# A change to a kernel

A Trainium2 kernel in raw Bass. Each change is traced through the code before it is run; then its result is given, and at the end why.

## The inputs

From the reference program:

~~~python
D_MODEL = 1024
BATCH = 1
SEQ = 512
DEPTH = 1
D_MIX = D_MODEL
D_S5 = D_MIX // 2
S5_GROUP = 16
N_S5_GROUPS = D_S5 // S5_GROUP
S5_STATE = 64
D_GDN = D_MIX - D_S5
GDN_HEAD_DIM = 128
N_GDN_HEADS = D_GDN // GDN_HEAD_DIM
CONV_WIDTH = 4
CHUNK = 64
D_IN = D_S5 + 4 * D_GDN + 2 * N_GDN_HEADS
N_EXPERT_GROUPS = 4
EXPERTS_PER_GROUP = 8
N_EXPERTS = N_EXPERT_GROUPS * EXPERTS_PER_GROUP
TOP_K_IN_GROUP = 2
D_EXPERT = D_MODEL // 4
N_MOD = 6
EPS = 1e-6
DEPTH_2 = 2
N_META = 16
BLOCK = 128
PAD = BLOCK - N_META
D_RNN = D_MODEL
LRU_BLOCKS = 8
LRU_BS = D_RNN // LRU_BLOCKS
LRU_C = 8.0
CONV_A = 4
N_Q_HEADS = 16
N_KV_HEADS = 2
HEAD_DIM = 64
Q_PER_KV = N_Q_HEADS // N_KV_HEADS
WINDOW = 128
Q_DIM = N_Q_HEADS * HEAD_DIM
KV_DIM = N_KV_HEADS * HEAD_DIM
EVEN_IN = 2 * D_RNN + Q_DIM + 2 * KV_DIM
EVEN_MIX = D_RNN + Q_DIM
D_SSM = 2 * D_MODEL
SSD_HEADDIM = 64
SSD_HEADS = D_SSM // SSD_HEADDIM
SSD_GROUPS = 8
SSD_HPG = SSD_HEADS // SSD_GROUPS
SSD_STATE = 128
CONV_C = 4
def setup_inputs(seed=0):
    out = dict(first_inputs(seed))
    for name, value in second_inputs(seed + 1).items():
        if name != "x":
            out[name + "_2"] = value
    return out
def setup_inputs(seed=0):
    import zlib
    import numpy as np
    out = dict(_drawn_inputs(seed))
    spreads = {}
    factors = {'norm1_g': 3.403,
     'lam_re': 64.0,
     'log_step': 101.464,
     's5_b_re': 158.568,
     's5_b_im': 150.832,
     's5_c_re': 167.456,
     's5_c_im': 157.536,
     'w_glu': 2.837,
     'b_glu': 64.0,
     'gdn_norm_g': 3.889,
     'l0_lru_b_a_2': 33.578,
     'l0_lru_b_x_2': 8.0,
     'l0_ffn_conv_b_2': 5.375,
     'l1_ssm_conv_b_2': 7.726,
     'l1_ffn_conv_b_2': 8.0,
     'norm2_g': 6.214,
     'lam_im': 35.304}
    for name, (base, spread) in spreads.items():
        noise = np.random.default_rng([zlib.crc32(name.encode()), seed]).standard_normal(out[name].shape)
        drawn = base * np.exp(spread * noise) if base else spread * noise
        out[name] = jnp.asarray(drawn.astype(out[name].dtype))
    for name, factor in factors.items():
        out[name] = (out[name] * factor).astype(out[name].dtype)
    return out
~~~

## The kernel

This version passes the check below. Parts that the changes do not touch are left out, as marked.

~~~python
from contextlib import ExitStack
import numpy as np
import concourse.bass as bass
from concourse import mybir
F32 = mybir.dt.float32
I32 = mybir.dt.int32
U32 = mybir.dt.uint32
ALU = mybir.AluOpType
# ... lines 9 to 15 stand in the diff
META = 16
T2 = SEQ + META
# ... lines 18 to 20 left out
S5_TILES = 16
HEADS = 4
CHUNKS = SEQ // P
LEVELS = 7
EXPERTS = 32
# ... lines 26 to 44 stand in the diff
Q_HEADS = 16
HEAD = 64
Q_TILES = Q_HEADS * HEAD // P
# ... lines 48 to 50 left out
SSD_H = 32
CH2 = [(0, META)] + [(META + P * i, P) for i in range(4)]
WSLOTS = 4
UNIT = 16 * P
# ... lines 55 to 62 left out
U0, Q0, ENDED, _q = {}, {}, [], 0
for _name, _units, _tiles, _ended in STAGES:
    U0[_name], Q0[_name] = len(ENDED), _q
# ... lines 66 to 68 left out
        ENDED += [("tile_done", 2), ("tile_done", 4)]
        for _m in range(_MOD2 // 2):
            ENDED += [("tile_done", 4 + 2 * (_m + 1)), ("mod_done", _MOD1 + 2 * _m + 1), ("mod_done", _MOD1 + 2 * _m + 2)]
    else:
        ENDED += [("tile_done", _q + _ended(_u)) for _u in range(_units)]
# ... lines 74 to 77 left out
DOWN_K = FF // 2
# ... lines 79 to 86 left out
PCOL, _n = {}, 0
for _name, _w in PARAMS:
    PCOL[_name] = _n
# ... lines 90 to 96 stand in the diff
    _n += _w
NCON = _n
FAR = 1e30
def shape_constants():
    out = np.zeros((P, NCON), np.float32)
    def put(name, a):
        out[:, CCOL[name]:CCOL[name] + a.shape[-1]] = a
# ... lines 104 to 118 left out
    put("dist2", np.concatenate([np.full((P, META), float(P), np.float32), far((dist >= 0) & (dist < P), dist)], 1))
# ... lines 120 to 125 stand in the diff
    with ExitStack() as ctx:
        def sb(name, *shape, dt=F32):
            return ctx.enter_context(nc.sbuf_tensor(name, [P, *shape], dt))
        sems = {}
        def sem(name):
            if name not in sems:
                sems[name] = ctx.enter_context(nc.semaphore(name))
            return sems[name]
        h = sb("h", DT, T2)
        u = sb("u", DT, T2)
        ring = sb("ring", WSLOTS, UNIT)
        par = sb("par", NPAR)
        con = sb("con", NCON)
        sq = sb("sq", 2, T2)
        rs = sb("rs", T2)
        tmp = sb("tmp", 2, T2 + 4)
        mod = sb("mod", 48)
        modg = sb("modg", 2 * DT)
        work = sb("work", WORK)
        ps = ctx.enter_context(nc.psum_tensor("ps", [P, 8, 512], F32))
        def at(off, *shape):
            n = int(np.prod(shape))
            v = work[:, off:off + n]
            if len(shape) == 1:
                return v
            names = " ".join(f"d{i}" for i in range(len(shape)))
            return v.rearrange(f"p ({names}) -> p {names}", **{f"d{i}": s for i, s in enumerate(shape)})
        def pcol(name, i=0, n=1):
            return par[:, PCOL[name] + i:PCOL[name] + i + n]
        def ccol(name, i=0, n=1):
            return con[:, CCOL[name] + i:CCOL[name] + i + n]
        ident, ones, upto, eps = ccol("ident", 0, P), ccol("ones", 0, P), ccol("upto", 0, P), ccol("eps")
        def pair(q, half=0, n=512):
            return ps[:, 2 * (q % 2) + half, 0:n]
        def pair2(q):
            return ps[:, 2 * (q % 2):2 * (q % 2) + 2, 0:HALF]
# ... lines 162 to 168 stand in the diff
        F1 = 12288
        us5 = at(F1, NS5, SEQ)
# ... lines 171 to 178 left out
        tabt = [at(F1 + 9728 + 512 * n, SEQ) for n in range(2)]
        f5 = [at(F1 + 10752 + 512 * n, SEQ) for n in range(2)]
# ... lines 181 to 187 stand in the diff
        beta, gate, csum, gtot, ecs, etail, egt, bcs, sp1, sp2, sp3, sp4 = [
            at(WORK - 64 - 16 * (n + 1), CHUNKS * HEADS) for n in range(12)]
# ... lines 190 to 201 left out
        state = [at(F1 + 16384, HEADS, P), at(6144, HEADS, P)]
# ... lines 203 to 235 stand in the diff
        v_fm = at(13728, T2)
# ... lines 237 to 266 left out
        def _(sp):
            def load_unit(n, slot, waits=True):
                if waits:
                    name, count = ENDED[n - WSLOTS]
                    sp.wait_ge(sem(name), count)
                sp.dma_start(ring[:, slot, :], a["stream"][n]).then_inc(sem(f"unit_loaded{slot}"), 16)
            def stream_first(stage):
                n0, units = U0[stage], dict((s[0], s[1]) for s in STAGES)[stage]
                for n in range(n0, n0 + min(WSLOTS, units)):
                    load_unit(n, n % WSLOTS, n >= WSLOTS)
            def stream_rest(stage):
                n0, units = U0[stage] + WSLOTS, dict((s[0], s[1]) for s in STAGES)[stage] - WSLOTS
                trips = max(units, 0) // WSLOTS
                if trips > 1 and stage != "in1":
                    per = ENDED[n0][1] - ENDED[n0 - WSLOTS][1]
                    with sp.Fori(0, trips) as i:
                        for j in range(WSLOTS):
                            slot = (n0 + j) % WSLOTS
                            sp.wait_ge(sem("tile_done"), i * per + ENDED[n0 + j - WSLOTS][1])
# ... lines 286 to 291 left out
            sp.dma_start(par[:, :], a["params"]).then_inc(sem("inputs_loaded"), 16)
            sp.dma_start(con[:, :], a["consts"]).then_inc(sem("inputs_loaded"), 16)
            sp.dma_start(h[:, :, META:T2], a["x_fm"]).then_inc(sem("inputs_loaded"), 16)
            sp.dma_start(s5w, a["s5"]).then_inc(sem("inputs_loaded"), 16)
# ... lines 296 to 338 stand in the diff
                stream_rest(stage)
            for k in range(DT):
# ... lines 341 to 347 stand in the diff
                pe.wait_ge(sem(f"unit_loaded{n % WSLOTS}"), 16 * (n // WSLOTS + 1))
            def out_tile(q, n, b0, rhs, ncols, free, normed=None):
                pe.wait_ge(sem("tile_read"), free)
                if ncols <= 512:
                    parts = [(0, 0, ncols)]
                else:
                    parts = [(0, 0, ncols // 2), (1, ncols // 2, ncols // 2)]
# ... lines 355 to 361 left out
                m.then_inc(sem("tile_done"), 1)
# ... lines 363 to 371 left out
            pe.wait_ge(sem("inputs_loaded"), INPUTS)
# ... lines 373 to 393 stand in the diff
                n = n0 + t // 2 if t < NS5 else IN1_UNIT[t - NS5]
# ... lines 395 to 404 left out
            def s5_in(j):
# ... lines 406 to 409 left out
                lo = 32 * (j % 4)
# ... lines 411 to 414 left out
            def s5_out(j):
# ... lines 416 to 418 left out
                lo = 32 * (j % 4)
# ... lines 420 to 423 left out
            for j in range(S5_TILES):
                in1(NS5 + j)
                s5_in(j)
                if j == 0:
                    pe.wait_ge(sem("mod_read"), 1)
                mod_unit(MOD2_UNIT[j], 2 * j, 32, 3)
                if j >= 8:
# ... lines 431 to 433 left out
                    pe.matmul(ps[:, 1, 0:SEQ], ones, sq[:, j % 2, 0:SEQ], start=True, stop=True
                              ).then_inc(sem("squares_used"), 1)
# ... lines 436 to 442 stand in the diff
                out_tile(Q0["glu"] + t, U0["glu"], 4 * t, [y5[:, k, :] for k in range(NS5)], SEQ, Q0["glu"] + t + 1)
# ... lines 444 to 450 left out
            for c in range(CHUNKS):
# ... lines 452 to 454 left out
                bank = 4 + 2 * (c % 2)
# ... lines 456 to 459 left out
                m.then_inc(sem("turned"), 1)
# ... lines 461 to 540 left out
                out_tile(Q0["out1"] + t, U0["out1"] + t // 2, 8 * (t % 2), [mix[:, k, :] for k in range(DT)], SEQ,
                         Q0["out1"] + t + 1)
# ... lines 543 to 552 left out
                        pe.wait_ge(sem("xtok_read"), 2 * c + s - 1)
# ... lines 554 to 557 left out
            for c in range(CHUNKS):
                for j in range(c + 1):
                    pe.matmul(ps[:, 1, 32 * c:32 * c + 32], ones if j < c else ccol("strict", 0, P), r32[5][:, j, :],
                              start=(j == 0), stop=(j == c))
# ... lines 562 to 567 stand in the diff
                if s:
# ... lines 569 to 571 left out
                m.then_inc(sem("xt_done"), 1)
            def gate_up(s):
                p = s % 2
                pe.wait_ge(sem("xt_read"), s + 1)
                for n in (2 * s, 2 * s + 1):
# ... lines 577 to 589 stand in the diff
                pe.wait_ge(sem("hidden_ready"), s + 1)
# ... lines 591 to 595 left out
            def down(s):
# ... lines 597 to 603 stand in the diff
                    for k in range(2):
# ... lines 605 to 611 stand in the diff
            gate_up(0)
# ... lines 613 to 620 left out
            pe.wait_ge(sem("moe_ready"), CHUNKS)
# ... lines 622 to 634 left out
                out_tile(q0 + t, n0 + t // 2, 8 * (t % 2), u2, T2, q0 + t + 1, None if t else 3 * DT)
# ... lines 636 to 642 stand in the diff
# ... lines 643 to 660 left out
            ATT = [(c, hp) for c in range(len(CH2)) for hp in range(Q_TILES)]
            def scores(n):
                c, hp = ATT[n]
                lo, cnt = CH2[c]
                if n >= 2:
                    pe.wait_ge(sem("scores_read"), n - 1)
                for e in range(2):
                    rows = slice(64 * e, 64 * e + 64)
# ... lines 669 to 679 left out
            def turn(n):
                c, hp = ATT[n]
# ... lines 682 to 692 left out
            def attend(n):
                c, hp = ATT[n]
                cnt = CH2[c][1]
                pe.wait_ge(sem("prob_turned_read"), n + 1)
# ... lines 697 to 705 stand in the diff
# ... lines 706 to 746 left out
                    m.then_inc(sem("tile_done"), 1)
# ... lines 748 to 830 left out
        def _(act):
# ... lines 832 to 838 left out
            def norm_root(n, ncols, banks=None):
# ... lines 840 to 845 left out
                else:
# ... lines 847 to 863 stand in the diff
# ... lines 864 to 866 left out
                act.activation(rs[:, 0:SEQ], ps[:, 1, 0:SEQ], ACT.Sqrt, bias=eps).then_inc(sem("l2_read"), 1)
            q0 = Q0["in1"]
            for t in range(NS5):
                act.wait_ge(sem("tile_done"), q0 + t + 1)
                act.activation(us5[:, t, :], pair(q0 + t), ACT.Copy).then_inc(sem("tile_read"), 1)
            for j in range(16):
                q = q0 + NS5 + j
                act.wait_ge(sem("tile_done"), q + 1)
# ... lines 875 to 885 left out
                if j >= 8:
                    act.wait_ge(sem("silu_qkv"), j - 7)
                    act.wait_ge(sem("squares_used"), j - 1)
                    act.activation(sq[:, j % 2, 0:SEQ], qkv[:, j - 8, :], ACT.Square).then_inc(sem("squares_ready"), 1)
                    if j > 8:
# ... lines 891 to 897 stand in the diff
            act.wait_ge(sem("softplus_arg"), 1)
            act.activation(sp2, sp2, ACT.Exp).then_inc(sem("softplus_exp"), 1)
            act.wait_ge(sem("softplus_one"), 1)
            act.activation(sp3, sp3, ACT.Ln)
            act.activation(sp4[:, 0:HEADS], pcol("a_log", 0, HEADS), ACT.Exp).then_inc(sem("softplus_ln"), 1)
# ... lines 903 to 906 left out
                act.wait_ge(sem("tile_done"), Q0["glu"] + t + 1)
# ... lines 908 to 939 left out
            for c in range(CHUNKS):
# ... lines 941 to 943 left out
                act.activation(o_gdn[:, :, c * P:(c + 1) * P], ps[:, 6, :].rearrange("p (h n) -> p h n", h=HEADS),
                               ACT.Copy).then_inc(sem("o_read"), 1)
# ... lines 946 to 950 left out
            for c in range(CHUNKS):
                for s in range(2):
# ... lines 953 to 958 stand in the diff
            act.activation(r1[6], r1[6], ACT.Exp).then_inc(sem("choice_exp"), 1)
            def rows_out_of_psum(s):
                act.wait_ge(sem("xt_done"), s + 1)
                if s >= 2:
                    act.wait_ge(sem("gu_done"), s - 1)
                act.activation(xbt[s % 2].rearrange("p k n -> p (k n)").rearrange("p (s n) -> p s n", s=2), ps[:, 2:4, :],
                               ACT.Copy).then_inc(sem("xt_read"), 1)
            def gate_silu(s):
                act.wait_ge(sem("gu_done"), s + 1)
# ... lines 968 to 976 stand in the diff
            for s in range(len(MSTEPS)):
                if s + 1 < len(MSTEPS):
# ... lines 979 to 985 stand in the diff
# ... lines 986 to 991 left out
            def tile_copy(q, out, func=ACT.Copy, scale=1.0):
                act.wait_ge(sem("tile_done"), q + 1)
# ... lines 994 to 1030 left out
            ATT = [(c, hp) for c in range(len(CH2)) for hp in range(Q_TILES)]
# ... lines 1032 to 1062 left out
                    act.wait_ge(sem("tile_done"), q + 1)
# ... lines 1064 to 1074 left out
                            act.wait_ge(sem("tile_done"), i * 4 + (q0 + 2 * j + e + 1))
# ... lines 1076 to 1089 left out
                    act.wait_ge(sem("tile_done"), i * 2 + (q0 + j + 1))
# ... lines 1091 to 1095 left out
                act.wait_ge(sem("tile_done"), t + (q0 + 1))
# ... lines 1097 to 1150 left out
        def _(dve):
            def ts(out, x, s1, s2, op0, op1=None):
                return dve.tensor_scalar(out, x, s1, s2, op0, op1) if op1 is not None else dve.tensor_scalar(out, x, s1, None, op0)
            def tt(out, x, y, op):
                return dve.tensor_tensor(out, x, y, op)
            def stt(out, x, s, y, op0, op1):
                return dve.scalar_tensor_tensor(out=out, in0=x, scalar=s, in1=y, op0=op0, op1=op1)
# ... lines 1158 to 1183 left out
            def log1p_args(x, m, e):
                ts(m, x, 0.0, None, hi_)
# ... lines 1186 to 1200 stand in the diff
            ts(S(2), S(1), INV_2PI, ROUND, mul, add)
# ... lines 1202 to 1210 left out
            dve.drain()
# ... lines 1212 to 1218 stand in the diff
            tt(S(17), li, li, mul)
# ... lines 1220 to 1236 left out
            for n, (p_, q_) in enumerate(((13, 14), (14, 13))):
# ... lines 1238 to 1243 left out
                else:
                    tt(t1, t1, t2, add)
                    dve.drain()
# ... lines 1247 to 1253 stand in the diff
            norm_apply(0, lambda k: modg[:, k:k + 1], lambda k: h[:, k, META:T2], lambda k: u[:, k, 0:SEQ], SEQ,
# ... lines 1255 to 1325 left out
            head_normed(7)
# ... lines 1327 to 1333 stand in the diff
            ch = lambda x: x.rearrange("p (c h) -> p c h", c=CHUNKS)
# ... lines 1335 to 1377 left out
                dve.wait_ge(sem("turned"), c + 1)
# ... lines 1379 to 1392 left out
            dve.wait_ge(sem("turned"), CHUNKS)
# ... lines 1394 to 1399 left out
            for v in range(LEVELS):
                for c in range(CHUNKS):
# ... lines 1402 to 1404 left out
# ... lines 1405 to 1411 stand in the diff
                dve.reciprocal(rs[:, 0:SEQ], rs[:, 0:SEQ])
# ... lines 1413 to 1433 left out
                dve.wait_ge(sem("tile_done"), Q0["out1"] + t + 1)
# ... lines 1435 to 1484 left out
            dve.wait_ge(sem("places_done"), 1)
# ... lines 1486 to 1510 left out
            tt(r32[0], r32[0], e32[0].unsqueeze(1).broadcast_to([P, CHUNKS, EXPERTS]), mul)
# ... lines 1512 to 1517 stand in the diff
            dve.drain()
# ... lines 1519 to 1526 stand in the diff
                    dve.wait_ge(sem("ht_done"), s - 1)
                tt(h_b[:, s % 2, :], silu_b[:, s % 2, :], ps[:, s % 2, D_EXPERT:], mul).then_inc(sem("hidden_ready"), 1)
            def hidden_out_of_psum(s):
                dve.wait_ge(sem("ht_done"), s + 1)
                if s:
                    dve.wait_ge(sem("dn_done"), s)
                dve.tensor_copy(ht_b, ps[:, 4, 0:2 * P].rearrange("p (k n) -> p k n", k=2)).then_inc(sem("ht_read"), 1)
            def rows_ready(s):
                dve.wait_ge(sem("dn_done"), s + 1)
                if s >= 2:
                    dve.wait_ge(sem(f"rows_stored{s % 2}"), 16 * (s // 2))
                dve.tensor_copy(yb[s % 2].rearrange("p (s n) -> p s n", s=2), ps[:, 5:7, :]).then_inc(sem("dn_read"), 1)
# ... lines 1539 to 1560 left out
            dve.drain()
# ... lines 1562 to 1571 stand in the diff
                    ).then_inc(sem("moe_added"), 1)
# ... lines 1573 to 1602 left out
            ATT = [(c, hp) for c in range(len(CH2)) for hp in range(Q_TILES)]
# ... lines 1604 to 1769 left out
        def _(pool):
# ... lines 1771 to 1788 left out
            for v in range(LEVELS):
                mask = ccol("levels", v * P, P).unsqueeze(1).broadcast_to([P, HEADS, P])
                for c in range(CHUNKS):
                    if v == 0:
                        pool.wait_ge(sem("a_ready"), c + 1)
# ... lines 1794 to 1823 stand in the diff
# ... lines 1824 to 1848 left out
    w0 = a["l0_w_in_2"]
    q0 = 2 * LRU * P
    kv = q0 + Q_TILES * P
    kdup = [w0[:, kv + HEAD * h:kv + HEAD * (h + 1)] for h in (0, 0, 1, 1)]
    w0 = np.concatenate([w0[:, :kv], *kdup, w0[:, kv + P:kv + 2 * P]], 1)
# ... lines 1854 to 1856 left out
    parts = [ada[:128], in1[:32], *mixed,
             _blocks(a["w_glu"][0]), _blocks(a["w_out"][0]),
             _pad(_blocks(w0, order0)), _blocks(a["l0_w_out_2"]),
             _blocks(a["l0_ffn_w_up_2"], pairs), _down(a["l0_ffn_w_down_2"]),
             _blocks(np.ascontiguousarray(a["l1_w_in_2"][:, :48 * P])), _blocks(a["l1_w_out_2"]),
             _blocks(a["l1_ffn_w_up_2"], pairs), _down(a["l1_ffn_w_down_2"])]
# ... lines 1863 to 1868 left out
    return np.concatenate([_columns(t) for t in w], 1)
def _params(a):
    pairs = np.array([t for i in range(FF) for t in (i, FF + i)])
    rows = lambda v: np.broadcast_to(np.asarray(v).reshape(1, -1), (P, np.asarray(v).size))
# ... lines 1873 to 1892 left out
    return np.concatenate([values[name] for name, _ in PARAMS], 1)
# ... lines 1894 to 1936 left out
~~~

## The check

Each version is built for the chip and then run in the instruction-level simulator with its race detector on. The run must end, and the outputs must be finite and agree with the reference within bounds. A version can fail by a data race, a semaphore race, a deadlock, NaN or inf, wrong values, a read of memory that it has not written, or a refusal by the build. The simulator fills memory that was never written with NaN and refuses most reads of bytes that still belong to an earlier tile.

## Change 1, to the kernel above

~~~diff
--- before.py
+++ after.py
@@ -9,7 +9,7 @@
 ACT = mybir.ActivationFunctionType
 AX = mybir.AxisListType.X
 P = 128
-WORK = 29990
+WORK = 30720
 D = 1024
 DT = D // P
 SEQ = 512
@@ -26,19 +26,24 @@
 GROUPS = 4
 D_EXPERT = 256
 MROWS = 64
-MSLOTS = 5
 OVER = 16
-MSTEPS = [kind for _ in range(8) for kind in (0, 0, 1)]
-MBASE, MEXPERTS = [], []
+MSTEPS = [0, 0, 0, 0] + 6 * [1, 0, 0] + [1, 1]
+MSLOTS = 6
+MPAIR, MWHICH, MSLOT, MBEFORE, MLOADS = [], [], [], [], []
 for _s, _over in enumerate(MSTEPS):
     _n = MSTEPS[:_s].count(_over)
-    MBASE.append(EXPERTS * MROWS + P * _n if _over else P * _n)
-    MEXPERTS.append((2 * _n, 2 * _n + 1))
-MROWS_ALL = EXPERTS * MROWS + OVER * MROWS
-def moe_slot(n):
-    return n % MSLOTS
-def moe_loads(n):
-    return sum(1 for m in range(n + 1) if m % MSLOTS == n % MSLOTS and not MSTEPS[m // 2])
+    MPAIR.append(EXPERTS // 2 + _n if _over else _n)
+    for _e in range(2):
+        _m = 2 * _n + _e
+        if _over:
+            _slot = 4 + _m % 2 if _m < 14 else _m - 12
+        else:
+            _slot = _m if _m < 6 else (_m - 6) % 4
+        MBEFORE.append(max([_i // 2 for _i, _t in enumerate(MSLOT) if _t == _slot], default=None))
+        MWHICH.append(_m)
+        MSLOT.append(_slot)
+        MLOADS.append(sum(1 for _i, _t in enumerate(MSLOT) if _t == _slot and not MSTEPS[_i // 2]))
+NOWHERE = 4096
 CONV_C = 4
 CONV_F = 3
 LRU = 8
@@ -90,7 +95,8 @@
     _n += _w
 NPAR = _n
 CONSTS = [("ident", P), ("ones", P), ("upto", P), ("levels", LEVELS * P), ("dist1", META + P), ("dist2", META + 2 * P),
-          ("dist0", META), ("strict", P), ("grp_rank", GROUPS), ("exp_rank", EXPERTS), ("row", 1), ("eps", 1), ("ln", 1)]
+          ("dist0", META), ("strict", P), ("grp_rank", GROUPS), ("exp_rank", EXPERTS), ("col", P), ("tok_at", 2 * CHUNKS),
+          ("out_at", 2 * CHUNKS), ("row", 1), ("eps", 1), ("ln", 1)]
 CCOL, _n = {}, 0
 for _name, _w in CONSTS:
     CCOL[_name] = _n
@@ -120,6 +126,10 @@
     put("grp_rank", np.broadcast_to(GROUPS - np.arange(GROUPS, dtype=np.float32), (P, GROUPS)))
     put("exp_rank", np.broadcast_to(EXPERTS - np.arange(EXPERTS, dtype=np.float32), (P, EXPERTS)))
     put("row", i.astype(np.float32))
+    put("col", np.broadcast_to(np.arange(P, dtype=np.float32), (P, P)))
+    token = i + P * (np.arange(2 * CHUNKS) % CHUNKS)[None, :]
+    put("tok_at", (token - NOWHERE).astype(np.float32))
+    put("out_at", (2 * token + np.arange(2 * CHUNKS)[None, :] // CHUNKS - NOWHERE).astype(np.float32))
     put("eps", np.full((P, 1), EPS, np.float32))
     return out
 def program(nc, a):
@@ -162,7 +172,7 @@
         def halves(x):
             return x.rearrange("p (s n) -> p s n", s=2)
         cz = at(0, DT, 63)
-        modrow = at(512, P)[0:32, :]
+        modrow = at(512, P)
         mix = at(0, DT, SEQ)
         z1 = at(4096, HEADS, SEQ)
         qkv = at(6144, 12, SEQ)
@@ -181,7 +191,7 @@
         z5 = [at(F1 + 11776 + 512 * n, SEQ) for n in range(2)]
         p5 = [at(F1 + 12800 + 512 * n, SEQ) for n in range(4)]
         st5 = [[at(F1 + 14848 + 1024 * b + 512 * n, SEQ) for n in range(2)] for b in range(2)]
-        s5s = sb("s5s", 24, S5_TILES)
+        s5s = at(30040, 24, S5_TILES)
         sig = p5[0]
         cbuf = [tmp[:, b, 0:SEQ + 3] for b in range(2)]
         wgate = at(WORK - 64, DT, 8)
@@ -203,33 +213,38 @@
         v_new = at(F1 + 16896, HEADS, P)
         dtmp = tmp[:, 0, 0:SEQ].rearrange("p (h n) -> p h n", h=HEADS)
         egb = tmp[:, 1, 0:SEQ].rearrange("p (h n) -> p h n", h=HEADS)
-        wrouter = sb("wrouter", DT, GROUPS + EXPERTS)
-        zeros = at(F1 + 16896, 512)
-        xtok = ring[:, 0:2, :].rearrange("p s n -> p (s n)").rearrange("p (c n) -> p c n", c=CHUNKS)
-        mw = [at(4096 + 3 * UNIT * n, 3 * UNIT) for n in range(4)]
-        mw.append(ring[:, 0:3, :].rearrange("p s n -> p (s n)"))
+        wrouter = at(29750, DT, GROUPS + EXPERTS)
+        mw = [at(3 * UNIT * n, 3 * UNIT) for n in (1, 2, 3, 0)]
+        mw += [ring[:, 0:3, :].rearrange("p s n -> p (s n)"), at(4 * 3 * UNIT, 3 * UNIT)]
         uf = u[:, :, :].rearrange("p k n -> p (k n)")
         xb = [uf[:, D * p:D * (p + 1)] for p in range(2)]
         xbt = [uf[:, D * (2 + p):D * (3 + p)].rearrange("p (k n) -> p k n", k=DT) for p in range(2)]
-        yb = [at(D * p, D) for p in range(2)]
-        silu_b = at(2048, 2, D_EXPERT)
-        h_b = at(2560, 2, D_EXPERT)
-        ht_b = at(3072, 2, P)
-        ocmp = at(3328, OVER, EXPERTS)
-        R0 = 28672
+        yb = [x.rearrange("p s n -> p (s n)")[:, 0:D] for x in (sq[:, :, :], tmp[:, :, :])]
+        silu_b = ring[:, 3, 0:512].rearrange("p (s n) -> p s n", s=2)
+        h_b = ring[:, 3, 512:1024].rearrange("p (s n) -> p s n", s=2)
+        ht_b = ring[:, 3, 1024:1280].rearrange("p (s n) -> p s n", s=2)
+        slot_row = ring[:, 3, 0:8 * P].rearrange("p (n r) -> p n r", n=2 * CHUNKS)
+        slot_is = ring[:, 3, 1024:1408].rearrange("p (n t s) -> p n t s", n=2 * CHUNKS, t=2)
+        slot_ge = ring[:, 3, 1408:1600].rearrange("p (n s) -> p n s", n=2 * CHUNKS)
+        xtok = at(4 * 3 * UNIT, CHUNKS, D)
+        R0 = 4 * 3 * UNIT + CHUNKS * D
+        ocmp = at(R0 + 1264, OVER, EXPERTS)
         logit = at(R0, CHUNKS, GROUPS + EXPERTS)
         r32 = [at(R0 + 144 + 128 * n, CHUNKS, EXPERTS) for n in range(6)]
         r4 = [at(R0 + 912 + 16 * n, CHUNKS, GROUPS) for n in range(4)]
-        r1 = [at(R0 + 976 + 4 * n, CHUNKS) for n in range(12)]
+        r1 = [rs[:, 64 + 4 * n:64 + 4 * (n + 1)] for n in range(12)]
         e32 = [at(R0 + 1024 + 32 * n, EXPERTS) for n in range(6)]
         slots = at(R0 + 1216, 2 * CHUNKS)
-        slot_id = at(R0 + 1224, 2 * CHUNKS).bitcast(U32)
-        orank = at(R0 + 1232, OVER)
-        over_id = at(R0 + 1248, OVER).bitcast(U32)
-        y1, y2, moe = at(4096, CHUNKS, D), at(8192, CHUNKS, D), at(12288, CHUNKS, D)
-        rows_in = nc.dram_tensor("rows_in", (MROWS_ALL, D), F32).ap()
-        rows_out = nc.dram_tensor("rows_out", (MROWS_ALL, D), F32).ap()
-        wdt = sb("wdt", DT, SSD_H)
+        slot_n = [at(R0 + 1224 + 8 * n, 2 * CHUNKS) for n in range(2)]
+        orank = at(R0 + 1240, OVER)
+        move_f = at(R0 + 864, 2, len(MSTEPS))
+        over_id = rs[:, 0:OVER].bitcast(U32)
+        move = rs[:, 16:16 + 2 * len(MSTEPS)].bitcast(U32).rearrange("p (t s) -> p t s", t=2)
+        moe = at(12288, CHUNKS, D)
+        yk = at(4096, CHUNKS, 2, D)
+        rows_in = nc.dram_tensor("rows_in", (SEQ, D), F32).ap()
+        rows_out = nc.dram_tensor("rows_out", (2 * SEQ, D), F32).ap()
+        wdt = at(29860, DT, SSD_H)
         mix0 = at(0, 2 * LRU, T2)
         q_fm = at(8448, Q_TILES, T2)
         k_fm = at(12672, 2, T2)
@@ -296,43 +311,46 @@
             sp.dma_start(wgate, a["w_gates"].rearrange("p (k n) -> p k n", k=DT)).then_inc(sem("inputs_loaded"), 16)
             sp.dma_start(wrouter[:, :, :], a["w_router"].rearrange("p (k n) -> p k n", k=DT)).then_inc(sem("inputs_loaded"), 16)
             sp.dma_start(h[:, :, 0:META], a["meta_fm"]).then_inc(sem("inputs_loaded"), 16)
-            sp.dma_start(wdt[:, :, :], a["w_dt"].rearrange("p (k n) -> p k n", k=DT)).then_inc(sem("inputs_loaded"), 16)
             stream_first("mod1")
             stream_rest("mod1")
             for stage in ("in1", "glu"):
                 stream_first(stage)
                 stream_rest(stage)
-            sp.wait_ge(sem("zeroed"), 2)
-            sp.dma_start(rows_in.rearrange("(p r) n -> p (r n)", p=P).rearrange("p (m n) -> p m n", n=512),
-                         zeros.unsqueeze(1).broadcast_to([P, MROWS_ALL * D // P // 512, 512])).then_inc(sem("rows_zeroed"), 16)
             stream_first("out1")
+            assert U0["in0"] % WSLOTS == 3
             def load_expert(n):
-                s, kind = n // 2, MSTEPS[n // 2]
-                rows = a["experts"][MEXPERTS[s][n % 2] * P:(MEXPERTS[s][n % 2] + 1) * P, :]
-                slot = moe_slot(n)
-                if n >= MSLOTS:
-                    sp.wait_ge(sem("gu_done"), (n - MSLOTS) // 2 + 1)
+                slot, before = MSLOT[n], MBEFORE[n]
+                rows = a["experts"][MWHICH[n] * P:(MWHICH[n] + 1) * P, :]
+                if before is not None:
+                    sp.wait_ge(sem("gu_done"), before + 1)
                 sp.dma_start(mw[slot][:, 0:2 * UNIT], rows[:, 0:2 * UNIT]).then_inc(sem(f"gu_loaded{slot}"), 16)
-                if n >= MSLOTS:
-                    sp.wait_ge(sem("dn_done"), (n - MSLOTS) // 2 + 1)
+                if before is not None:
+                    sp.wait_ge(sem("dn_done"), before + 1)
                 sp.dma_start(mw[slot][:, 2 * UNIT:], rows[:, 2 * UNIT:]).then_inc(sem(f"dn_loaded{slot}"), 16)
-            def load_rows(s):
-                if s >= 2:
-                    sp.wait_ge(sem("xt_done"), s - 1)
-                sp.dma_start(xb[s % 2], rows_in[MBASE[s]:MBASE[s] + P, :]).then_inc(sem(f"rows_loaded{s % 2}"), 16)
             sp.wait_ge(sem("mix1_ready"), 8)
-            for n in range(4):
+            for n in range(3):
                 load_expert(n)
-            sp.wait_ge(sem("rows_scattered"), 16 * 8)
-            for s in range(len(MSTEPS)):
-                load_rows(s)
-                if s >= 2 and not MSTEPS[s]:
-                    load_expert(2 * s)
-                    load_expert(2 * s + 1)
+            sp.wait_ge(sem("tile_done"), Q0["out1"] + DT)
+            load_expert(3)
+            load_expert(4)
+            sp.wait_ge(sem("xtok_stored"), 16 * CHUNKS)
+            sp.wait_ge(sem("moves_ready"), 2)
+            load_expert(5)
+            for n in range(6, 2 * len(MSTEPS)):
+                if not MSTEPS[n // 2]:
+                    load_expert(n)
             sp.wait_ge(sem("dn_done"), len(MSTEPS) - 1)
-            stream_first("in0")
+            for n in range(U0["in0"] + 1, U0["in0"] + WSLOTS):
+                load_unit(n, n % WSLOTS)
+            for p in range(2):
+                sp.wait_ge(sem(f"rows_stored{p}"), 16 * (len(MSTEPS) // 2))
+            for c in range(CHUNKS):
+                sp.dma_start(yk[:, c, :, :], rows_out[2 * P * c:2 * P * (c + 1), :].rearrange("(p t) n -> p t n", t=2)
+                             ).then_inc(sem(f"result_loaded{c // 2}"), 16)
+            load_unit(U0["in0"], U0["in0"] % WSLOTS)
             sp.wait_ge(sem("moe_added"), DT)
             sp.dma_start(w_lru, a["w_lru"].rearrange("p (m k n) -> p m k n", m=2, k=LRU)).then_inc(sem("lru_loaded"), 16)
+            sp.dma_start(wdt[:, :, :], a["w_dt"].rearrange("p (k n) -> p k n", k=DT)).then_inc(sem("lru_loaded"), 16)
             stream_rest("in0")
             for stage in ("out0", "up0", "down0", "in2", "out2", "up2", "down2"):
                 stream_first(stage)
@@ -341,7 +359,7 @@
                 sp.wait_ge(sem("h_updated"), 3 * DT + k + 1)
                 sp.dma_start(a["out"][:, k, :], h[:, k, META:T2]).then_inc(sem("out_stored"), 16)
             sp.wait_ge(sem("out_stored"), 16 * DT)
-        INPUTS = 16 * 8
+        INPUTS = 16 * 7
         @block.tensor
         def _(pe):
             def unit_wait(n):
@@ -373,21 +391,22 @@
             pe.wait_ge(sem("cz_ready"), 1)
             def mod_unit(n, t0, tiles, bank):
                 unit_wait(n)
-                for t in (t0, t0 + 1):
-                    for k in range(DT):
-                        b = 8 * (t - t0) + k
-                        m = pe.matmul(ps[0:tiles, bank, 0:P], cz[:, k, 31 - t:31 - t + tiles],
-                                      ring[:, n % WSLOTS, b * P:(b + 1) * P], start=(t == 0 and k == 0),
-                                      stop=(t == tiles - 1 and k == DT - 1))
+                row = t0 // 2
+                for kk in range(4):
+                    for odd in range(2):
+                        for half in range(2):
+                            b, quad = 8 * odd + 4 * half + kk, 32 * (2 * odd + half)
+                            m = pe.matmul(ps[quad:quad + 32, bank, 0:P], cz[:, 4 * half + kk, 31 - row:63 - row],
+                                          ring[:, n % WSLOTS, b * P:(b + 1) * P], start=(row == 0 and kk == 0),
+                                          stop=(row == tiles // 2 - 1 and kk == 3), tile_position=(0, quad))
                 m.then_inc(sem("mod_done"), 1)
-            def mod_turned(count, tiles, bank):
+            def mod_turned(count, bank):
                 pe.wait_ge(sem("mod_copied"), count)
-                pe.transpose(ps[:, bank, 256:256 + tiles], modrow[0:tiles, :], ident[0:tiles, 0:tiles]
-                             ).then_inc(sem("mod_turned"), 1)
+                pe.transpose(ps[:, bank, 256:256 + P], modrow, ident).then_inc(sem("mod_turned"), 1)
             norm_sums(0, False)
             for n in range(8):
                 mod_unit(n, 2 * n, 16, 3)
-            mod_turned(1, 16, 3)
+            mod_turned(1, 3)
             q0, n0 = Q0["in1"], U0["in1"]
             u1 = [u[:, k, 0:SEQ] for k in range(DT)]
             def in1(t):
@@ -436,7 +455,7 @@
                 if j:
                     s5_out(j - 1)
             s5_out(S5_TILES - 1)
-            mod_turned(2, 32, 3)
+            mod_turned(2, 3)
             unit_wait(U0["glu"])
             pe.wait_ge(sem("y5_gelu"), NS5)
             for t in range(NS5):
@@ -562,6 +581,11 @@
             for j in range(CHUNKS):
                 m = pe.matmul(ps[:, 1, 128:160], ones, r32[5][:, j, :], start=(j == 0), stop=(j == CHUNKS - 1))
             m.then_inc(sem("places_done"), 1)
+            pe.wait_ge(sem("slots_ready"), 1)
+            for n in range(2 * CHUNKS):
+                m = pe.matmul(ps[:, 7, 0:2 * len(MSTEPS)], slot_row[:, n, :],
+                              slot_is[:, n].rearrange("p t s -> p (t s)"), start=(n == 0), stop=(n == 2 * CHUNKS - 1))
+            m.then_inc(sem("places_done"), 1)
             def rows_turned(s):
                 p = s % 2
                 pe.wait_ge(sem(f"rows_loaded{p}"), 16 * (s // 2 + 1))
@@ -577,13 +601,13 @@
                     if MSTEPS[s]:
                         pe.wait_ge(sem(f"over_loaded{n % 2}"), 16 * (MSTEPS[:s].count(1) + 1))
                     else:
-                        pe.wait_ge(sem(f"gu_loaded{moe_slot(n)}"), 16 * moe_loads(n))
+                        pe.wait_ge(sem(f"gu_loaded{MSLOT[n]}"), 16 * MLOADS[n])
                 if s >= 2:
                     pe.wait_ge(sem("hidden_ready"), s - 1)
                 for k in range(DT):
                     for e in range(2):
                         m = pe.matmul(ps[64 * e:64 * e + 64, p, :], xbt[p][:, k, 64 * e:64 * e + 64],
-                                      mw[moe_slot(2 * s + e)][:, k * 512:(k + 1) * 512],
+                                      mw[MSLOT[2 * s + e]][:, k * 512:(k + 1) * 512],
                                       start=(k == 0), stop=(k == DT - 1), tile_position=(0, 64 * e))
                 m.then_inc(sem("gu_done"), 1)
             def hidden_turned(s):
@@ -597,7 +621,7 @@
                 pe.wait_ge(sem("ht_read"), s + 1)
                 if not MSTEPS[s]:
                     for n in (2 * s, 2 * s + 1):
-                        pe.wait_ge(sem(f"dn_loaded{moe_slot(n)}"), 16 * moe_loads(n))
+                        pe.wait_ge(sem(f"dn_loaded{MSLOT[n]}"), 16 * MLOADS[n])
                 if s:
                     pe.wait_ge(sem("dn_read"), s)
                 for half in range(2):
@@ -605,7 +629,7 @@
                         for e in range(2):
                             w0 = 2 * UNIT + k * D + 512 * half
                             m = pe.matmul(ps[64 * e:64 * e + 64, 5 + half, :], ht_b[:, k, 64 * e:64 * e + 64],
-                                          mw[moe_slot(2 * s + e)][:, w0:w0 + 512],
+                                          mw[MSLOT[2 * s + e]][:, w0:w0 + 512],
                                           start=(k == 0), stop=(k == 1), tile_position=(0, 64 * e))
                 m.then_inc(sem("dn_done"), 1)
             rows_turned(0)
@@ -636,7 +660,7 @@
             def lru_gates(i):
                 pe.wait_ge(sem("lru_conv"), i + 1)
                 if i == 0:
-                    pe.wait_ge(sem("lru_loaded"), 16)
+                    pe.wait_ge(sem("lru_loaded"), 32)
                 if i:
                     pe.wait_ge(sem("lru_sig"), i)
                 for n in range(2):
@@ -697,9 +721,9 @@
                 if n >= 2:
                     pe.wait_ge(sem("attended_read"), n - 1)
                 parts = key_parts(c)
-                for e in range(2):
-                    for i, (_, kn, vc) in enumerate(parts):
-                        kv = hp // 4
+                kv = hp // 4
+                for i, (_, kn, vc) in enumerate(parts):
+                    for e in range(2):
                         m = pe.matmul(ps[64 * e:64 * e + 64, 6 + n % 2, 0:cnt], v_tok[0:kn, vc, 64 * kv:64 * kv + 64],
                                       prob_t[0:kn, n % 2, e, i * P:i * P + cnt], start=(i == 0),
                                       stop=(i == len(parts) - 1), tile_position=(0, 64 * e))
@@ -847,17 +871,17 @@
                     act.activation(rs[:, 0:ncols], ps[:, 6, 0:ncols], ACT.Sqrt, bias=eps, scale=1.0 / D
                                    ).then_inc(sem("root_ready"), 1)
             act.wait_ge(sem("inputs_loaded"), INPUTS)
-            act.wait_ge(sem("zeroed"), 1)
+            act.wait_ge(sem("cz_zeroed"), 1)
             act.activation(cz[:, :, 31], pcol("c", 0, DT), ACT.Silu).then_inc(sem("cz_ready"), 1)
             norm_squares(0, lambda k: h[:, k, META:T2], lambda k: ("inputs_loaded", INPUTS), 0, SEQ)
             norm_root(0, SEQ)
-            act.activation(s5s[:, 0, :], pcol("log_step", 0, 16), ACT.Exp).then_inc(sem("s5_step"), 1)
+            act.activation(s5s[:, 0, :], pcol("log_step", 0, 16), ACT.Exp).then_inc(sem("s5_trig"), 1)
             act.wait_ge(sem("s5_angle"), 1)
             act.activation(s5s[:, 6, :], s5s[:, 5, :], ACT.Exp)
             act.activation(s5s[:, 8, :], s5s[:, 3, :], ACT.Sin)
             act.activation(s5s[:, 7, :], s5s[:, 4, :], ACT.Sin).then_inc(sem("s5_trig"), 1)
             act.wait_ge(sem("mod_done"), 8)
-            act.activation(modrow[0:16, :], ps[0:16, 3, 0:P], ACT.Copy).then_inc(sem("mod_copied"), 1)
+            act.activation(modrow, ps[:, 3, 0:P], ACT.Copy).then_inc(sem("mod_copied"), 1)
             def head_root(i):
                 act.wait_ge(sem("squares_used"), DT + i + 1)
                 if i:
@@ -891,7 +915,7 @@
                         head_root(j - 9)
             head_root(7)
             act.wait_ge(sem("mod_done"), 24)
-            act.activation(modrow, ps[0:32, 3, 0:P], ACT.Copy).then_inc(sem("mod_copied"), 1)
+            act.activation(modrow, ps[:, 3, 0:P], ACT.Copy).then_inc(sem("mod_copied"), 1)
             for t in range(NS5):
                 act.wait_ge(sem("y5_ready"), t + 1)
                 act.activation(y5[:, t, :], y5[:, t, :], ACT.Gelu_apprx_tanh).then_inc(sem("y5_gelu"), 1)
@@ -953,6 +977,8 @@
                     act.wait_ge(sem("xtok_done"), 2 * c + s + 1)
                     act.activation(xtok[:, c, 512 * s:512 * (s + 1)], ps[:, 2 + s, :], ACT.Copy
                                    ).then_inc(sem("xtok_read"), 1)
+                act.wait_ge(sem("xtok_read"), 2 * c + 2)
+                act.dma_start(rows_in[P * c:P * (c + 1), :], xtok[:, c, :]).then_inc(sem("xtok_stored"), 16)
             act.wait_ge(sem("choice_arg"), 1)
             act.activation(r4[1], r4[1], ACT.Exp).then_inc(sem("choice_exp"), 1)
             act.wait_ge(sem("choice_arg"), 2)
@@ -968,9 +994,6 @@
                 if s >= 2:
                     act.wait_ge(sem("hidden_ready"), s - 1)
                 act.activation(silu_b[:, s % 2, :], ps[:, s % 2, 0:D_EXPERT], ACT.Silu).then_inc(sem("silu_ready"), 1)
-            def store_block(s):
-                act.wait_ge(sem("dn_read"), s + 1)
-                act.dma_start(rows_out[MBASE[s]:MBASE[s] + P, :], yb[s % 2]).then_inc(sem(f"rows_stored{s % 2}"), 16)
             rows_out_of_psum(0)
             gate_silu(0)
             rows_out_of_psum(1)
@@ -979,7 +1002,6 @@
                     gate_silu(s + 1)
                 if s + 2 < len(MSTEPS):
                     rows_out_of_psum(s + 2)
-                store_block(s)
             act.wait_ge(sem("softplus_arg"), 2)
             act.activation(lam8[:, 1, :], lam8[:, 1, :], ACT.Exp).then_inc(sem("softplus_exp"), 1)
             act.wait_ge(sem("softplus_one"), 2)
@@ -1186,15 +1208,14 @@
                 ts(e, x, -1.0, None, mul)
                 dve.drain()
                 return tt(e, e, x, lo_)
-            dve.memset(cz, 0.0).then_inc(sem("zeroed"), 1)
-            dve.memset(zeros, 0.0).then_inc(sem("zeroed"), 1)
+            dve.memset(cz, 0.0).then_inc(sem("cz_zeroed"), 1)
             dve.memset(tmp[:, 0, 0:3], 0.0).then_inc(sem("tile_read"), 1)
             dve.memset(tmp[:, 1, 0:3], 0.0).then_inc(sem("tile_read"), 1)
             dve.drain().then_inc(sem("pads_ready"), 1)
             dve.wait_ge(sem("inputs_loaded"), INPUTS)
             S = lambda n: s5s[:, n, :]
             lr, li = pcol("lam_re", 0, 16), pcol("lam_im", 0, 16)
-            dve.wait_ge(sem("s5_step"), 1)
+            dve.wait_ge(sem("s5_trig"), 1)
             tt(S(5), lr, S(0), mul)
             tt(S(1), li, S(0), mul)
             dve.drain()
@@ -1212,7 +1233,7 @@
             tt(S(4), S(4), S(3), hi_)
             dve.drain()
             ts(S(4), S(4), -1.0, float(np.float32(np.pi / 2)), mul, add).then_inc(sem("s5_angle"), 1)
-            dve.wait_ge(sem("s5_trig"), 1)
+            dve.wait_ge(sem("s5_trig"), 2)
             tt(S(15), S(6), S(7), mul)
             tt(S(10), S(6), S(8), mul)
             tt(S(11), lr, lr, mul)
@@ -1247,7 +1268,13 @@
                     ts(s5ck[1], t1, -1.0, None, mul)
                 dve.drain()
             dve.wait_ge(sem("mod_turned"), 1)
-            tt(mod[:, 0:16], ps[:, 3, 256:272], pcol("b_ada", 0, 16), add).then_inc(sem("mod_read"), 1)
+            def mod_columns(t0, tiles):
+                turned = ps[:, 3, 256:256 + P].rearrange("p (o h r) -> p h r o", o=2, h=2)[:, :, 0:tiles // 2, :]
+                out = mod[:, t0:t0 + tiles].rearrange("p (r o) -> p r o", o=2)
+                tt(out, turned[:, 0], pcol("b_ada", t0, tiles).rearrange("p (r o) -> p r o", o=2), add)
+                dve.drain()
+                tt(out, turned[:, 1], out, add).then_inc(sem("mod_read"), 1)
+            mod_columns(0, 16)
             dve.drain()
             stt(modg[:, 0:DT], mod[:, DT:2 * DT], 1.0, pcol("norm1_g", 0, DT), add, mul)
             dve.drain()
@@ -1327,7 +1354,7 @@
             dve.wait_ge(sem("s5_out_done"), S5_TILES)
             stt(y5[:, 3, :], us5[:, 3, :], pcol("s5_d", 3), ps[:, 7, 0:SEQ], mul, add).then_inc(sem("y5_ready"), 1)
             dve.wait_ge(sem("mod_turned"), 2)
-            tt(mod[:, 16:48], ps[:, 3, 256:288], pcol("b_ada", 16, 32), add).then_inc(sem("mod_read"), 1)
+            mod_columns(16, 32)
             dve.drain()
             stt(modg[:, DT:2 * DT], mod[:, 4 * DT:5 * DT], 1.0, pcol("norm2_g", 0, DT), add, mul)
             ab = ps[:, 3, 384:416].rearrange("p (c h) -> p c h", c=CHUNKS)
@@ -1405,7 +1432,6 @@
                     tt(y_inv[:, c], y_inv[:, c], heads(b + 1), sub).then_inc(sem("inverse_ready"), 1)
                 dve.drain()
             dve.memset(state[0], 0.0).then_inc(sem("state_ready"), 1)
-            dve.wait_ge(sem("rows_zeroed"), 16)
             def out_normed(c):
                 tok = slice(c * P, (c + 1) * P)
                 dve.wait_ge(sem("o_norm_read"), c + 1)
@@ -1512,6 +1538,7 @@
             ts(orank, orank, float(P), ccol("row"), mul, add)
             dve.drain()
             tt(r32[4], r32[2], r32[0], add)
+            dve.tensor_copy(over_id, orank).then_inc(sem("moves_ready"), 1)
             dve.drain()
             tt(r32[0], r32[4], r32[1], mul)
             tt(r32[2], r32[4], r32[3], mul)
@@ -1519,8 +1546,26 @@
             dve.tensor_reduce(slots[:, 0:CHUNKS], r32[0], AX, add)
             dve.tensor_reduce(slots[:, CHUNKS:], r32[2], AX, add)
             dve.drain()
-            dve.tensor_copy(slot_id, slots).then_inc(sem("slots_ready"), 1)
-            dve.tensor_copy(over_id, orank).then_inc(sem("slots_ready"), 1)
+            nst = len(MSTEPS)
+            by_slot = lambda x, n: x.unsqueeze(2).broadcast_to([P, 2 * CHUNKS, n])
+            steps_at = lambda lo, n: ccol("col", lo, n).unsqueeze(1).broadcast_to([P, 2 * CHUNKS, n])
+            ts(slot_n[0], slots, 1.0 / P, None, mul)
+            dve.drain()
+            tt(slot_ge[:, :, 1:nst], by_slot(slot_n[0], nst - 1), steps_at(1, nst - 1), ALU.is_ge)
+            dve.drain()
+            dve.tensor_reduce(slot_n[1], slot_ge[:, :, 1:nst], AX, add)
+            dve.drain()
+            stt(slots, slot_n[1], -float(P), slots, mul, add)
+            tt(slot_ge, by_slot(slot_n[1], nst), steps_at(0, nst), ALU.is_equal)
+            dve.drain()
+            tt(slot_row, by_slot(slots, P), steps_at(0, P), ALU.is_equal)
+            tt(slot_is[:, :, 0, :], slot_ge, by_slot(ccol("tok_at", 0, 2 * CHUNKS), nst), mul)
+            tt(slot_is[:, :, 1, :], slot_ge, by_slot(ccol("out_at", 0, 2 * CHUNKS), nst), mul)
+            dve.drain().then_inc(sem("slots_ready"), 1)
+            dve.wait_ge(sem("places_done"), 2)
+            ts(move_f, ps[:, 7, 0:2 * nst].rearrange("p (t s) -> p t s", t=2), float(NOWHERE), None, add)
+            dve.drain()
+            dve.tensor_copy(move, move_f).then_inc(sem("moves_ready"), 1)
             def hidden(s):
                 dve.wait_ge(sem("silu_ready"), s + 1)
                 if s >= 2:
@@ -1562,10 +1607,10 @@
             ts(L(0), L(2), -8.0, None, mul)
             ts(L(3), L(2), 8.0, None, mul)
             for c in range(CHUNKS):
-                dve.wait_ge(sem("rows_gathered"), 16 * 8)
-                ts(moe[:, c, :], y1[:, c, :], r1[7][:, c:c + 1], None, mul)
-                dve.drain()
-                stt(moe[:, c, :], y2[:, c, :], r1[8][:, c:c + 1], moe[:, c, :], mul, add).then_inc(sem("moe_ready"), 1)
+                dve.wait_ge(sem(f"result_loaded{c // 2}"), 32)
+                ts(moe[:, c, :], yk[:, c, 0, :], r1[7][:, c:c + 1], None, mul)
+                dve.drain()
+                stt(moe[:, c, :], yk[:, c, 1, :], r1[8][:, c:c + 1], moe[:, c, :], mul, add).then_inc(sem("moe_ready"), 1)
             for k in range(DT):
                 dve.wait_ge(sem("moe_turned"), k + 1)
                 stt(h[:, k, META:T2], ps[:, k % 2, :], mod[:, 5 * DT + k:5 * DT + k + 1], h[:, k, META:T2], mul, add
@@ -1794,30 +1839,35 @@
                     else:
                         pool.wait_ge(sem("ax_done"), CHUNKS * (v - 1) + c + 1)
                     pool.tensor_tensor(a_lev[:, c], amat[:, c], mask, ALU.mult).then_inc(sem("level_ready"), 1)
-            pool.wait_ge(sem("slots_ready"), 1)
-            pool.wait_ge(sem("xtok_read"), 8)
-            pool.wait_ge(sem("rows_zeroed"), 16)
-            for n in range(2 * CHUNKS):
-                pool.indirect_dma_start(out=rows_in, out_offset=bass.IndirectOffsetOnAxis(ap=slot_id[:, n:n + 1], axis=0),
-                                        in_=xtok[:, n % CHUNKS, :], in_offset=None).then_inc(sem("rows_scattered"), 16)
-            pool.wait_ge(sem("slots_ready"), 2)
-            pool.wait_ge(sem("rows_scattered"), 16 * 8)
-            for n in range(2 * len(MSTEPS)):
-                if MSTEPS[n // 2]:
-                    if n >= MSLOTS:
-                        pool.wait_ge(sem("gu_done"), (n - MSLOTS) // 2 + 1)
-                        pool.wait_ge(sem("dn_done"), (n - MSLOTS) // 2 + 1)
-                    o = MEXPERTS[n // 2][n % 2]
-                    pool.indirect_dma_start(out=mw[moe_slot(n)], out_offset=None, in_=a["experts"],
-                                            in_offset=bass.IndirectOffsetOnAxis(ap=over_id[:, o:o + 1], axis=0),
-                                            bounds_check=EXPERTS * P - 1, oob_is_err=False
-                                            ).then_inc(sem(f"over_loaded{n % 2}"), 16)
-            pool.wait_ge(sem("rows_stored0"), 16 * (len(MSTEPS) // 2))
-            pool.wait_ge(sem("rows_stored1"), 16 * (len(MSTEPS) // 2))
-            for n in range(2 * CHUNKS):
-                pool.indirect_dma_start(out=(y1 if n < CHUNKS else y2)[:, n % CHUNKS, :], out_offset=None, in_=rows_out,
-                                        in_offset=bass.IndirectOffsetOnAxis(ap=slot_id[:, n:n + 1], axis=0)
-                                        ).then_inc(sem("rows_gathered"), 16)
+            def gather_rows(s):
+                pool.indirect_dma_start(out=xb[s % 2], out_offset=None, in_=rows_in,
+                                        in_offset=bass.IndirectOffsetOnAxis(ap=move[:, 0, MPAIR[s]:MPAIR[s] + 1], axis=0),
+                                        bounds_check=SEQ - 1, oob_is_err=False).then_inc(sem(f"rows_loaded{s % 2}"), 16)
+            def gather_expert(n):
+                o = MWHICH[n]
+                pool.indirect_dma_start(out=mw[MSLOT[n]], out_offset=None, in_=a["experts"],
+                                        in_offset=bass.IndirectOffsetOnAxis(ap=over_id[:, o:o + 1], axis=0),
+                                        bounds_check=EXPERTS * P - 1, oob_is_err=False
+                                        ).then_inc(sem(f"over_loaded{n % 2}"), 16)
+            def scatter_rows(s):
+                pool.indirect_dma_start(out=rows_out, in_=yb[s % 2], in_offset=None,
+                                        out_offset=bass.IndirectOffsetOnAxis(ap=move[:, 1, MPAIR[s]:MPAIR[s] + 1], axis=0),
+                                        bounds_check=2 * SEQ - 1, oob_is_err=False).then_inc(sem(f"rows_stored{s % 2}"), 16)
+            pool.wait_ge(sem("moves_ready"), 1)
+            pool.wait_ge(sem("moves_ready"), 2)
+            pool.wait_ge(sem("xtok_stored"), 16 * CHUNKS)
+            gather_rows(0)
+            gather_rows(1)
+            for s in range(len(MSTEPS)):
+                if s + 2 < len(MSTEPS):
+                    pool.wait_ge(sem("xt_done"), s + 1)
+                    gather_rows(s + 2)
+                    if MSTEPS[s + 2]:
+                        pool.wait_ge(sem("dn_done"), MBEFORE[2 * s + 4] + 1)
+                        gather_expert(2 * s + 4)
+                        gather_expert(2 * s + 5)
+                pool.wait_ge(sem("dn_read"), s + 1)
+                scatter_rows(s)
             for n in range(len(CH2) * SSD_G):
                 c, g = n // SSD_G, n % SSD_G
                 (lo, cnt), b = CH2[c], n % 2
~~~

### Trace

1. The hunks in order.
 - WORK goes 29990 to 30720. MSTEPS becomes `[0,0,0,0] + 6*[1,0,0] + [1,1]`, with six weight slots and tables MPAIR, MWHICH, MSLOT, MBEFORE, MLOADS.
 - Constants `col`, `tok_at`, `out_at` are added (144 columns).
 - `modrow` takes 128 partitions. `s5s`, `wrouter`, `wdt` move into `work`.
 - `mw`, `xtok`, `yb`, `silu_b`, `h_b`, `ht_b`, `ocmp`, `r1`, `over_id`, `move`, `yk` get new places. `rows_in` is 512 rows, `rows_out` 1024.
 - SP: the zero fill of `rows_in` and `load_rows` go, the expert loads are reordered, and `yk` loads are added. INPUTS is 16*7.
 - PE: `mod_unit` uses four column tiles, bank 7 builds the moves, and `attend` swaps its loops.
 - ACT: `xtok` is stored to DRAM, and `s5_step` merges into `s5_trig`.
 - DVE: `mod_columns`, one-hot slot tables, `move`, and the combine from `yk`.
 - Pool: gathers into `xb`, expert gathers, scatters from `yb`.

2. Space. Three SBUF tensors go (384+288+256 = 928 floats); 730+144 = 874 come. The total falls. In `work`: `wrouter` 29750..30038, `s5s` 30040..30424, the twelve small arrays 30464..30656, `wgate` 30656..30720. `v_new` ends at 12288+16896+512 = 29696. No overlap among the printed first-layer views. `wdt` 29860..30116 is loaded after `moe_added`, and PE waits `lru_loaded` 32 for both DMAs. Second-layer views are partly left out.

3. INPUTS. The remaining DMAs are par, con, x, s5, gates, router, meta: seven, 112. This matches 16*7.

4. `s5_trig`. ACT adds 1 after the step and 1 after the last Sin, which waits on `s5_angle`. DVE waits 1, then 2. The second increment cannot come early. Closed.

5. `mod_unit`. For row r, `cz[:, k, 31-r:63-r]` has its nonzero column at m = r. Row 0 starts at 31, row 15 at 16..48, inside 63. Each quadrant gets `start` once, at row 0 and kk 0. The Trainium skill's PSUM page makes the clear per bank and quadrant, so four groups in bank 3 are independent. The transpose gives column 32*(2*odd+half)+r. The view `(o h r)` with r = 32 reads it, and `out` as `(r o)` gives tile 2r+o. The two adds have a drain between and one PSUM input each. `mod_turned(2)` writes 256:384; `ab` sits at 384:416. Closed.

6. Step tables. There are 24 steps: 16 regular, 8 over. Experts 0..5 take slots 0..5; m = 6,7 take 0,1 with MBEFORE 0; m = 8,9 take 2,3 with MBEFORE 1. Over step 4 takes slots 4,5 after step 2; step 22 takes 4,5 after step 19; step 23 takes 2,3 after step 20. MLOADS counts the load itself because MSLOT is appended first. Slots 4 and 5 are loaded by regular experts before any bounded gather, so skipped weight rows hold old weights.

7. Can Pool block itself? At s = 2 it waits `dn_done` 3 before `scatter_rows(2)`. Down of step 2 needs `dn_read` 2, whose copy is step 1 and waits no store. Rows 3 and 4 are already gathered. At s = 21 it waits `dn_done` 21, and scatters through step 20 are issued. No cycle.

8. `mw[5]` covers 24576..30720: `xtok`, the routing arrays and the router. `load_expert(5)` waits `xtok_stored` 64 and `moves_ready` 2. `move`, `over_id` and `r1` are in `rs` at 16..64, 0..16, 64..112. The routing arrays are dead by then as far as printed. Closed.

9. Ring slot 3. `slot_row`, `slot_is`, `slot_ge` end at 1600, under 2048. PE reads `slot_row` and `slot_is` before `places_done` 2; `silu_b` comes later behind `gu_done`. The in0 units reuse slots 0..2 after `dn_done` 23 and slot 3 after all scatters. Closed.

10. Move values. Counting thresholds 1..23 gives slot//128, then the remainder picks r. Each occupied row sums one nonzero term, token-4096, and +4096 restores the token. An empty row gets 0+4096 = 4096. `out_at` gives 2*token+choice, matching the `(p t) n` read of `rows_out`. All 1024 result rows are scattered, and SP waits 16*12 on each parity.

11. What does an empty row of `xb` hold? The gather has `bounds_check=SEQ - 1, oob_is_err=False`, so index 4096 is skipped and the partition row keeps its old bytes. Empty rows exist on every input: 1024 assignments against 2048 regular slots plus 1024 over slots. Before the change `rows_in` was zero filled and whole blocks were loaded, so every byte of `xb` was written.

12. Who wrote those bytes? `xb[0]` is `uf[:, 0:1024]` and `xb[1]` is `uf[:, 1024:2048]`, over `u` with rows of T2 = 528. Columns 512..527 are `u[:, 0, 512:528]`; then 1040..1055, 1568..1583 for k = 1, 2. The printed first-layer write is `u[:, k, 0:SEQ]` with SEQ = 512, and `u1` reads the same range. `u` was used at full T2 width only in layer two, after this. No memset of `u` is in the diff. The second norm and some scratch views are left out, so a flat use of `u` earlier cannot be excluded; no printed line writes the tails.

13. What follows for an unwritten tail? `rows_turned(0)` feeds all 128 rows of `xb[0]` to PE, the unwritten 16 columns of empty rows included. Those are NaN in the simulator. ACT reads them in its copy to `xbt`, and gate-up contracts over that feature, so if nothing stops the run before that, the gate sums of at least the empty rows would be NaN. If the turn multiplies by the identity, NaN*0 also spoils the occupied rows. The skipped scatter hides only the empty rows' final outputs, not the NaN on the way.

14. Other places. `yb` uses 1024 of 1056 and 1064 floats. The DVE copy writes it whole and waits for the scatter two steps back. `tmp` pads were already overwritten by `dtmp` and `egb`. `yk` 4096..12288 and `moe` 12288..16384 follow all stores. Each `result_loaded` wait of 32 counts both DMAs. `attend` interleaves partitions 0..63 and 64..127, separate quadrants, so its starts do not clear each other.

15. Weighing. Slots, semaphores, moves and PSUM flags close. The one printed access without a writer is the turn of empty `xb` rows over the 16-column tails of `u`, met at step 0 of the experts on every schedule. The forecast is NaN on the way, with doubt left by the unseen uses of `u`.

Verdict before the run: it produces NaN or inf (chance of passing: 42 in 100).

### Result

The version produced NaN or inf.

~~~text
NonfiniteError: ps has 1120 nan elements, 0.8544921875%
~~~

## Trying a fix

Steps 11 to 13 found it. 1120 is 0.8544921875% of 131072, the 128 by 1024 block `ps[:, 2:4, :]` read by `rows_out_of_psum`, and equals 16 tail columns times 70 empty rows. The tails of `u` inside both `xb` buffers need finite bytes.

~~~diff
--- before.py
+++ after.py
@@ -1210,4 +1210,5 @@
                 return tt(e, e, x, lo_)
             dve.memset(cz, 0.0).then_inc(sem("cz_zeroed"), 1)
+            dve.memset(u[:, 0:3, SEQ:T2], 0.0)
             dve.memset(tmp[:, 0, 0:3], 0.0).then_inc(sem("tile_read"), 1)
             dve.memset(tmp[:, 1, 0:3], 0.0).then_inc(sem("tile_read"), 1)
~~~

`u[:, 0:3, SEQ:T2]` covers flat columns 512..527, 1040..1055 and 1568..1583, all the tails in `xb[0]` and `xb[1]`. The first-layer writes cover the rest, so skipped rows keep finite values. The drains and `moves_ready` order the memset before the gathers, and no semaphore count or space changes. Left are a left-out early access to those tails by another engine, and a later fault that the NaN hid; both look unlikely. Chance of passing: 85 in 100.

The patched version failed with a semaphore race.

~~~text
SemaphoreRace: PE (I-3345) waits for semaphore $188 over_loaded0 >= 112, which can be met by Pool (I-13837) (incremented it to 112) and also by Pool (I-13852) (incremented it to 128): on hardware the wait may pass after either.
~~~

### A second try, on top of the first

The first fault is gone, and a second that it hid now shows. `gate_up(22)` waits `over_loaded0` 112, the seventh over step. Pool gathers step 22 at s = 20 into slots 4 and 5, and step 23 at s = 21 into slots 2 and 3. That second gather waits only `dn_done` 21, the end of step 20, so it is ordered neither after PE's wait nor after the first gather's increments. The final `[1, 1]` in `MSTEPS` set this off; each earlier over gather waits for the last over step's `down`, since it reuses slots 4 and 5. `over_loaded1` has the same gap. Step 23's gathers must follow the landing of step 22's. A wait in `gather_expert` mends both parities.

~~~diff
--- before.py
+++ after.py
@@ -1847,4 +1847,6 @@
             def gather_expert(n):
                 o = MWHICH[n]
+                if MSTEPS[:n // 2].count(1):
+                    pool.wait_ge(sem(f"over_loaded{n % 2}"), 16 * MSTEPS[:n // 2].count(1))
                 pool.indirect_dma_start(out=mw[MSLOT[n]], out_offset=None, in_=a["experts"],
                                         in_offset=bass.IndirectOffsetOnAxis(ap=over_id[:, o:o + 1], axis=0),
~~~

Before each later over gather, Pool waits for exactly the increments already issued on that parity, so the one to 128 follows the one to 112 that PE counts. The awaited gathers need nothing further from Pool, so no cycle arises. The printed waits on `rows_loaded`, `rows_stored`, `gu_loaded` and `dn_loaded` each precede the next increment. The risk is a third fault after the experts, where left-out second-layer views meet the new places. Chance of passing: 80 in 100.

The patched version passed the check.

The run confirms both hunks together; the wait was not tested alone, and the patched version was not run on a chip. The waits cure the race and give up the overlap of the gathers of steps 22 and 23 on one semaphore; for earlier steps they are redundant. Separate semaphores for step 23 would keep it. "waits only `dn_done` 21" omits `xt_done` 22, and "each earlier over gather" excludes step 4, which waits `dn_done` 3. "must follow the landing" is stricter than needed: separate semaphores for step 23 would be safe too.

## Why change 1 failed

The first rule comes from the simulator: memory never written is NaN, and a skipped row of a bounded gather leaves its destination as it was. Before the change `rows_in` was zero filled and whole blocks were loaded into `xb`, so `u` never showed through. With the tails initialised, empty rows hold finite leftovers, which are harmless because expert rows stay separate and the scatter skips them. For that reason a chip would likely be unharmed by this first fault (not run), provided its transpose keeps rows apart as the simulator's count shows.

The second rule concerns a wait for at least a count: with DMA increments of one size, as here, an increment that it did not count is safe only when it is ordered after the wait or after the increments that it counted. The Trainium skill's DMA page says that a wait on a semaphore shared by two DMAs in flight can pass before the first has landed, which is a chip hazard (not run). Before the change an over step was never followed directly by another.

The trace in hindsight. Steps 11 and 12 decided the first fault, by the skipped rows and the 16-column tail. Step 15 is false in "Slots, semaphores, moves and PSUM flags close": at s = 21 Pool gathers step 23's experts while step 22's may still be landing on the same `over_loaded` semaphores. Step 7 stopped at "No cycle" and did not test this; the patched version adds a wait for 16*7 = 112 on each. Step 13's conditional "NaN*0 also spoils the occupied rows" did not happen: that would give 16 * 128 = 2048 elements, more than the message counts. Step 2 is false in "No overlap among the printed first-layer views": `ocmp` at 29936..30448 lies over the end of `wrouter` and over `s5s`, and `e32` and `slots` also lie in `wrouter`; neither failure came from this. Step 12 left open the unseen uses of `u`; the first result bears out that the tails were unwritten.

To carry over. When a zero-filled staging buffer is replaced by a gather that skips out-of-range rows, find who wrote every byte of the destination, row tails of a flattened view included. Where two DMAs that share a semaphore can be in flight together and a wait counts the first but not the second, check that the second is ordered after that wait or after the first has landed, or give them separate semaphores.
